# A change to a kernel

A Trainium2 kernel in raw Bass. Each change is traced through the code before it is run; then its result is given, and at the end why.

## The inputs

From the reference program:

~~~python
D_MODEL = 1024
BATCH = 1
SEQ = 1024
DEPTH = 1
CHUNK = 64
Q_BLOCK = 128
EPS = 1e-6
POOL_WIDTH = D_MODEL // 4
POOL_WINDOWS = (2, 4, 8, 16)
POOL_GROUPS = len(POOL_WINDOWS)
POOL_GROUP = POOL_WIDTH // POOL_GROUPS
GLA_WIDTH = D_MODEL // 4
GLA_HEADS = 4
GLA_HEAD_DIM = GLA_WIDTH // GLA_HEADS
GLA_GATE_RANK = 16
GLA_TAU = 16.0
FOX_WIDTH = D_MODEL - POOL_WIDTH - GLA_WIDTH
FOX_HEAD_DIM = 64
FOX_HEADS = FOX_WIDTH // FOX_HEAD_DIM
D_FF = ((-(-8 * D_MODEL // 3)) + 255) // 256 * 256
IN_SIZES = (POOL_WIDTH,
            GLA_WIDTH, GLA_WIDTH, GLA_WIDTH, GLA_WIDTH,
            GLA_GATE_RANK,
            FOX_WIDTH, FOX_WIDTH, FOX_WIDTH,
            FOX_HEADS)
IN_WIDTH = sum(IN_SIZES)
CTX_LEN = 256
GRID_W = 64
N_MIXERS = 3
N_ATTN = (DEPTH + 2) // N_MIXERS
N_FNET = (DEPTH + 1) // N_MIXERS
N_RWKV = DEPTH // N_MIXERS
NORM_EPS = 1e-6
DA_HEADS = 8
DA_HEAD_DIM = D_MODEL // DA_HEADS // 2
ROPE_BASE = 10000.0
SUBLN_EPS = 1e-5
FN_GROUPS = 8
def setup_inputs(seed=0):
    out = dict(first_inputs(seed))
    for name, value in second_inputs(seed + 1).items():
        if name != "x":
            out[name + "_2"] = value
    return out
def setup_inputs(seed=0):
    import zlib
    import numpy as np
    out = dict(_drawn_inputs(seed))
    spreads = {}
    factors = {'ln1': 3.414,
     'b_a': 3.943,
     'gla_gn': 8.0,
     'ln2': 4.226,
     'ln_f': 2.736,
     'ctx_2': 4.021,
     'c_ctx_2': 2.996,
     'norm_gain_2': 8.0,
     'ada_b_2': 3.912,
     'final_gain_2': 7.858,
     'da_lam_q_2': 8.0,
     'da_lam_k_2': 8.0,
     'da_subln_gain_2': 22.206}
    for name, (base, spread) in spreads.items():
        noise = np.random.default_rng([zlib.crc32(name.encode()), seed]).standard_normal(out[name].shape)
        drawn = base * np.exp(spread * noise) if base else spread * noise
        out[name] = jnp.asarray(drawn.astype(out[name].dtype))
    for name, factor in factors.items():
        out[name] = (out[name] * factor).astype(out[name].dtype)
    return out
~~~

## The kernel

This version passes the check below. Parts that the changes do not touch are left out, as marked.

~~~python
import math
from collections import namedtuple
from contextlib import ExitStack
import numpy as np
import concourse.bass as bass
from concourse import mybir
F32 = mybir.dt.float32
F32R = mybir.dt.float32r
U32 = mybir.dt.uint32
ACT = mybir.ActivationFunctionType
ALU = mybir.AluOpType
AX = mybir.AxisListType
P = 128
D = 1024
KT = D // P
SEQ = 1024
NT = SEQ // P
HALF = SEQ // 2
CTX = 256
NKEY = SEQ + CTX
# ... lines 21 to 23 left out
D_FF = 2816
ADA_TILES = 3 * D // P
FT = D_FF // P
# ... lines 27 to 46 left out
def next_place(nc):
    return (nc.sbuf_base + 31) // 32 * 32
# ... lines 49 to 51 left out
        self.hh = self.sb("h_hi", [P, KT, SEQ], F32R)
        self.hl_at = next_place(nc)
        self.hl = self.sb("h_lo", [P, KT, SEQ], F32R)
        self.wh_at = next_place(nc)
        self.wh = self.sb("w_hi", [P, 2, D], F32R)
        at = self.wl_at = nc.sbuf_base
        self.wl = self.sb("w_lo", [P, 2, D], F32R)
# ... lines 59 to 79 left out
        self.core, self.name, self.stack = core, name, ExitStack()
# ... lines 81 to 89 left out
class Weights:
    def __init__(self, ph, core, bufs, last, pieces, raws=2):
        self.in_place = raws == 0
        self.raw = core.wraw if self.in_place else ph.sb("w_raw", [P, raws, D], F32)
        self.raw_of = [b % max(raws, 1) if raws else b for b in range(2)]
        self.core, self.bufs, self.last, self.pieces = core, bufs, last, pieces
        self.loaded = [ph.sem(f"w_loaded{b}") for b in range(2)]
        self.hi = [ph.sem(f"w_hi{b}") for b in range(2)]
        self.lo = [ph.sem(f"w_lo{b}") for b in range(2)]
        self.piece_done = ph.sem("piece_done")
# ... lines 100 to 118 left out
        before = [x for x in range(c) if self.bufs[x] == b]
# ... lines 120 to 149 left out
        last = pe.matmul(out, wl, rh, start=False, stop=(k == KT - 1))
# ... lines 151 to 155 left out
    def done(self, i, p):
# ... lines 157 to 191 left out
    def __init__(self, ph, core, y, hi, lo, groups, width, gain, bias=None, first_bank=0, slots=None, tmp=None):
        self.core, self.y, self.hi_t, self.lo_t = core, y, hi, lo
# ... lines 194 to 235 left out
class MixerWeights:
# ... lines 237 to 239 left out
        self.core = core
        self.loaded = [ph.sem(f"w_loaded{b}") for b in range(2)]
        self.hi = [ph.sem(f"w_hi{b}") for b in range(2)]
        self.lo = [ph.sem(f"w_lo{b}") for b in range(2)]
        self.piece_done = ph.sem("piece_done")
    def front(self, f):
        return (f + 1) % 2, f // 2, max(2 * f - 2, 0)
    def pair(self, i, c, first=False):
# ... lines 248 to 253 left out
    def done(self, i, p):
        return i * self.PAIR_PIECES + self.FRONT_PIECES + p + 1
    def pool_done(self, m):
        return 4 * self.PAIR_PIECES + self.FRONT_PIECES + m + 1
# ... lines 258 to 262 left out
    def round_hi(self, act, tile):
        b, use, _ = tile
        act.wait_ge(self.loaded[b], use * 16 + 16)
        act.activation(self.core.wh[:, b, :], self.core.wraw[:, b, :], ACT.Copy).then_inc(self.hi[b], 1)
    def subtract_lo(self, pool, tile):
        b, use, _ = tile
        pool.wait_ge(self.hi[b], use + 1)
        pool.tensor_tensor(self.core.wl[:, b, :], self.core.wraw[:, b, :], self.core.wh[:, b, :].bitcast(F32),
                           ALU.subtract).then_inc(self.lo[b], 1)
# ... lines 272 to 274 left out
    def contract(self, pe, tile, out, at, k):
# ... lines 276 to 280 left out
        last = pe.matmul(out, wl, rh, start=False, stop=(k == KT - 1))
        if k == KT - 1:
            last.then_inc(self.piece_done, 1)
def mixers(core, mix, mix_at, gates):
    nc, d, ps = core.nc, core.d, core.ps
    PAIRS, UNITS = 4, 16
    SLOTS, PIECE_BANK, O_BANK, FIRST_BANKS = 32, 7, 6, (6, 7)
    COUNT = [0, 0, 0, 3, 5, 1, 1, 1, 5, 1, 1, 1, 1, 1, 1, 2, 1, 1, 1, 1, 4, 1, 1, 1, 5, 2, 2, 2, 2, 0, 0, 0]
    FIRST_IN_SLOT = {4: 5, 8: 2}
    assert len(COUNT) == SLOTS and sum(COUNT) == 6 * KT
    units = [[(u // KT, u % KT) for u in range(sum(COUNT[:t]), sum(COUNT[:t + 1]))] for t in range(SLOTS)]
    ends = {t: p for t in range(SLOTS) for p, k in units[t] if k == KT - 1}
    assert len(ends) == 6
    pool_units = {t: [(u // KT, u % KT) for u in range(4 * (t - 2), 4 * (t - 1))] for t in range(2, 10)}
    POOL_COPY, POOL_MIX, POOL_SCALE = (4, 6, 8, 10), (16, 18, 29, 30), (17, 19, 30, 31)
# ... lines 296 to 301 stand in the diff
        v_hi_part = lambda j: v_parts[:, 4 * j:4 * j + 4, 0:4:3, :]
# ... lines 303 to 305 left out
        small_at = next_place(nc)
# ... lines 307 to 310 left out
        pt = [ph.sb(n, [P, 2, HALF], F32R) for n in ("pt_hi", "pt_lo")]
# ... lines 312 to 324 left out
        row = 4 * SEQ
        over = lambda name, shape, at, dt=F32: nc.alloc_sbuf_tensor_at(name, shape, dt, offset=at)
# ... lines 327 to 360 left out
        ws = MixerWeights(ph, core)
# ... lines 362 to 371 left out
        s_arg, s_exp, s_prod, s_tm, s_tev = (pg.sem(n) for n in ("exp_args", "exps", "products", "turned", "turned_copied"))
# ... lines 373 to 379 stand in the diff
        slot_of = lambda g, kt: kt % 3 if g else kt % 2
# ... lines 381 to 392 left out
        with nc.Block() as block:
            @block.sync
            def _(sync):
# ... lines 396 to 416 left out
                with sync.Fori(0, PAIRS - 1) as i:
                    for c in range(3):
                        ws.load(sync, ws.pair(i + 1, c), d["w_in"][14 + 3 * i + c, :, :])
                for j in range(2):
# ... lines 421 to 426 stand in the diff
                def normalise_second():
# ... lines 428 to 441 left out
                def pooled(c):
# ... lines 443 to 446 left out
                    pool.sem_inc(s_pooled, 1)
                def body(i, more):
                    for slot in range(SLOTS):
                        h, qb = slot // 16, slot % 16
                        if more and slot in (0, 3, 11):
                            ws.subtract_lo(pool, ws.pair(i + 1, (0, 3, 11).index(slot)))
                        if not more and slot < 2:
                            ws.subtract_lo(pool, ws.pool(slot))
                        if qb < 8:
                            n = (qb + 1) * P
                            pool.wait_ge(s["recips"], i * UNITS + h * 8 + qb + 1)
                            pool.nop(nofuse=True)
                            pool.tensor_scalar(block_of(qb)[:, 0:n], block_of(qb)[:, 0:n], rs[:, qb % 2:qb % 2 + 1], 1.0,
                                               ALU.mult, ALU.mult).then_inc(s["scaled"], 1)
                        if more:
                            continue
                        if slot == 8:
                            pool.wait_ge(s_pool_c, 32)
                        if slot in (8, 9):
                            lag_sum(0, slot - 8)
                        if slot == 10:
                            pooled(0)
                        if slot in (11, 12, 13):
                            lag_sum(1, slot - 11)
                        if slot == 24:
                            pool.wait_ge(s["scaled"], 2 + (i + 1) * UNITS)
                            lag_sum(1, 3)
                            pooled(1)
                            for n in range(2):
                                ws.subtract_lo(pool, ws.behind(n))
# ... lines 477 to 480 left out
                pool.sem_inc(s["scaled"], 2)
# ... lines 482 to 495 left out
            def _(act):
# ... lines 497 to 579 left out
                def probs(i, h, qb):
# ... lines 581 to 591 left out
                def turned(i, h, g, kt):
# ... lines 593 to 595 left out
                    act.wait_ge(s["pv_done"], n + 3 - back(g, kt))
                    act.activation(turned_hi(g, kt)[:, c0:HALF], turn_bank(g, kt)[:, c0:HALF], ACT.Copy)\
                       .then_inc(s["pt_hi"], 1)
                def pool_copy(m):
                    act.wait_ge(ws.piece_done, ws.pool_done(m))
                    act.activation(u[:, m // 2, half(m)], ps[PIECE_BANK][:, :], ACT.Copy).then_inc(s_u, 1)
# ... lines 602 to 606 left out
                def body(i, more):
                    for slot in range(SLOTS):
# ... lines 609 to 625 left out
                        if j >= 8:
                            for kt in second_turns[j]:
# ... lines 628 to 636 stand in the diff
                            piece(i + 1, slot)
# ... lines 638 to 641 left out
                        if slot == 30:
                            act.wait_ge(s["pv_done"], nth_pt(i, 1, 1, 3) + 3)
                            v_hi(i + 1, 0)
                    if more:
                        act.wait_ge(s["pv_done"], nth_pt(i, 1, 1, 7) + 3)
                        v_hi(i + 1, 1)
                act.sem_inc(s["probs"], 2)
# ... lines 649 to 660 left out
                act.activation(ngr[:, :], cst, ACT.Copy).then_inc(s["consts_r"], 1)
# ... lines 662 to 717 left out
            def _(dve):
# ... lines 719 to 773 left out
                def gated(pr):
                    for n in range(2):
                        yo = mix[:, 2 + pr, half(n)]
                        dve.wait_ge(s_rs, 4 * pr + n + 3)
                        dve.scalar_tensor_tensor(yo, ob[:, half(n)], core.cols[:, C_GN + pr:C_GN + pr + 1], rst[:, half(n)],
                                                 ALU.mult, ALU.mult).then_inc(s_y, 1)
                        dve.wait_ge(s_y, 4 * pr + 2 * n + 1)
                        dve.tensor_tensor(yo, yo, part(pr, 3)[:, half(n)], ALU.mult).then_inc(s_y, 1)
# ... lines 782 to 817 left out
                def maxes(i, h, qb):
                    dve.wait_ge(s["scored"], i * UNITS + h * 8 + qb + 1)
                    at = 1024 * (qb % 2)
                    dve.tensor_reduce(nm[:, qb % 2:qb % 2 + 1], core.psum[:, at:at + (qb + 1) * P], AX.X, ALU.max,
                                      negate=True).then_inc(s["maxed"], 1)
                def recip(i, h, qb):
                    dve.wait_ge(s["probs"], i * UNITS + h * 8 + qb + 3)
                    dve.reciprocal(rs[:, qb % 2:qb % 2 + 1], rs[:, qb % 2:qb % 2 + 1]).then_inc(s["recips"], 1)
                def turned(i, h, g, kt):
                    n = nth_pt(i, h, g, kt)
                    c0 = max(kt - 4 * g, 0) * P
                    dve.wait_ge(s["pt_hi"], n + 1)
                    dve.tensor_tensor(turned_lo(g, kt)[:, c0:HALF], turn_bank(g, kt)[:, c0:HALF],
                                      turned_hi(g, kt)[:, c0:HALF].bitcast(F32), ALU.subtract).then_inc(s["pt_lo"], 1)
                def output(i, h, g):
                    dve.wait_ge(s["pv_done"], nth_pt(i, h, g, nkt[g] - 1) + 3)
                    r, rest = slice(h * DH, (h + 1) * DH), slice((1 - h) * DH, (2 - h) * DH)
                    out = mix[r, 4 + i, g * HALF:(g + 1) * HALF]
                    dve.tensor_copy(out, ps[O_BANK][rest, :]).then_inc(s["o_rest"], 1)
                    dve.wait_ge(s["o_rest"], i * 4 + h * 2 + g + 1)
                    dve.tensor_tensor(out, ps[O_BANK][r, :], out, ALU.add).then_inc(s["o_read"], 1)
                def body(i, more):
                    for slot in range(SLOTS):
                        h, j = slot // 16, slot % 16
                        if slot == 16:
                            output(i, 0, 1)
                        if j < 8:
                            maxes(i, h, j)
                            if j:
                                recip(i, h, j - 1)
                        if j == 8:
                            recip(i, h, 7)
                            output(i, h, 0)
                        if 4 <= j < 8:
                            turned(i, h, 0, j - 4)
# ... lines 853 to 858 stand in the diff
                            gate_rows(i + 1, h)
                        if slot in (24, 25):
                            q_lo(i + 1, slot - 24)
                        if slot in (26, 27):
# ... lines 863 to 872 stand in the diff
                dve.sem_inc(s["pt_lo"], 2)
                dve.sem_inc(s["o_read"], 1)
# ... lines 875 to 941 left out
            def _(pe):
                pe.sem_inc(s["pt_turned"], 12)
                pe.sem_inc(s["pv_done"], 2)
# ... lines 945 to 1086 left out
                def body(i, more):
# ... lines 1088 to 1155 left out
                pe.wait_ge(s["consts_r"], 1)
# ... lines 1157 to 1164 stand in the diff
        self.fhi, self.flo, self.whi, self.wlo, self.wlo_dve = (
            ph.sem(n) for n in ("feat_hi", "feat_lo", "row_hi", "row_lo", "row_lo_dve"))
# ... lines 1167 to 1183 stand in the diff
    def pool(self, pool):
        for k in self.ON_POOL:
            self.row_rest(pool, k).then_inc(self.wlo, 1)
    def dve(self, dve):
# ... lines 1188 to 1200 stand in the diff
            for c in range(2):
# ... lines 1202 to 1206 left out
    def wait_row(self, pe, k):
        if k in self.ON_DVE:
            pe.wait_ge(self.wlo_dve, self.ON_DVE.index(k) + 1)
        else:
            pe.wait_ge(self.wlo, self.ON_POOL.index(k) + 1)
# ... lines 1212 to 1219 stand in the diff
        rows = [k for k in self.ORDER if k not in self.EARLY]
# ... lines 1221 to 1227 stand in the diff
        for j in js:
            k = self.ORDER[j]
            if j == 0:
                pe.wait_ge(self.read, t - 1)
            if t == 2 and k in self.EARLY:
# ... lines 1233 to 1239 left out
        self.core, self.rows, self.hi_t, self.lo_t, self.tmp, self.gain, self.bias = core, rows, hi, lo, tmp, gain, bias
# ... lines 1241 to 1278 left out
class QuadrantProducts:
    ORDER = ("p1", "p6", "p5", "p7", "p2", "p3", "p4")
    FROM_T = {"p5": 1, "p6": 2, "p7": 3, "p4": 4}
    BANK = {"p1": 0, "p2": 0, "p6": 1, "p7": 2, "p4": 2, "p5": 3, "p3": 3}
    FIRST = ("p1", "p6", "p5", "p7")
# ... lines 1284 to 1290 stand in the diff
        slots = {"p1": (80, 82), "p6": (84, 86), "p5": (88, 90), "p7": (92, 94)}
        hi_at = {q: mix_at + 1024 * a for q, (a, _) in slots.items()}
        lo_at = {q: mix_at + 1024 * b for q, (_, b) in slots.items()}
        for n, q in enumerate(("p2", "p3", "p4")):
            hi_at[q], lo_at[q] = core.wh_at + 2048 * n, core.wl_at + 2048 * n
        self.w_hi = {q: place(f"gu_{q}_hi", [P, HALF], hi_at[q], F32R) for q in self.ORDER}
        self.w_lo = {q: place(f"gu_{q}_lo", [P, HALF], lo_at[q], F32R) for q in self.ORDER}
# ... lines 1298 to 1300 left out
        self.raw = place("gu_w_next", [P, 2, D], mix_at + 96 * 1024)
# ... lines 1302 to 1310 left out
        self.s_raw = {q: place(f"gu_{n}_whole", [P, 4, HALF], mix_at + (40 + 16 * j) * 1024)
                      for j, (n, q) in enumerate((("s1", "p5"), ("s2", "p6"), ("s4", "p3")))}
        quadrant = lambda t, k: tuple(x[:, 4 * k:4 * k + 4, t * HALF:(t + 1) * HALF] for x in (core.hh, core.hl))
        self.a = {q: (x[0][:, :, :], x[1][:, :, :]) for q, x in S.items()}
        self.a.update(p1=quadrant(0, 0), p2=quadrant(0, 1), p4=quadrant(1, 1), p7=quadrant(1, 0))
# ... lines 1316 to 1323 left out
    def prepared(self, what):
        return self.PREPARED.index(what) + 1
# ... lines 1326 to 1330 left out
    def store_first(self, sync, i):
        if isinstance(i, int) and i == 0:
            sync.wait_ge(self.s["prepared"], self.prepared("hid1"))
        else:
            sync.wait_ge(self.s["summed"], self.summed(i, "hid1"))
        sync.dma_start(self.hid_dram[i, :, 0:HALF], self.hid[:, 0:HALF]).then_inc(self.s["stored1"], 16)
    def store_second(self, sync, i):
        if isinstance(i, int) and i == 0:
            sync.wait_ge(self.s["prepared"], self.prepared("hid2"))
        else:
            sync.wait_ge(self.s["summed"], self.summed(i, "hid2"))
        sync.dma_start(self.hid_dram[i, :, HALF:SEQ], self.hid[:, HALF:SEQ]).then_inc(self.s["stored2"], 16)
    def sums_of_weights(self, dve, i):
        s = self.s
        dve.wait_ge(s["loaded"], 32 * i)
        dve.tensor_tensor(self.t_raw["p5"][:, :], self.b12, self.b11, ALU.subtract).then_inc(s["t"], 1)
        dve.wait_ge(s["t"], 4 * (i - 1) + 1)
        dve.tensor_tensor(self.t_raw["p6"][:, :], self.b22, self.t_raw["p5"][:, :], ALU.subtract).then_inc(s["t"], 1)
        dve.tensor_tensor(self.t_raw["p7"][:, :], self.b22, self.b12, ALU.subtract).then_inc(s["t"], 1)
        dve.wait_ge(s["t"], 4 * (i - 1) + 2)
        if not (isinstance(i, int) and i == 1):
            dve.wait_ge(s["lo"], 7 * (i - 1))
        dve.tensor_tensor(self.t_raw["p4"][:, :], self.b21, self.t_raw["p6"][:, :], ALU.subtract).then_inc(s["t"], 1)
# ... lines 1354 to 1363 left out
    def rest_w(self, pool, i, q):
        src = self.plain[q] if q in self.plain else self.t_raw[q][:, :]
        pool.wait_ge(self.s["hi"], self.nth(i, q))
        if q not in self.plain:
            pool.wait_ge(self.s["t"], 4 * i)
        pool.tensor_tensor(self.w_lo[q][:, :], src, self.w_hi[q][:, :].bitcast(F32), ALU.subtract).then_inc(self.s["lo"], 1)
# ... lines 1370 to 1372 left out
        first = isinstance(i, int) and i == 1
# ... lines 1374 to 1415 left out
    def add_p7(self, dve, i):
        dve.wait_ge(self.s["summed"], self.summed(i, "v"))
        dve.wait_ge(self.s["done"], self.nth(i, "p7"))
        dve.tensor_tensor(self.v[:, :], self.core.ps[2][:, :], self.v[:, :], ALU.add).then_inc(self.s["summed"], 1)
    def first_half(self, dve, i):
        o = self.hid[:, 0:HALF]
        dve.wait_ge(self.s["stored1"], 16 * i)
        dve.wait_ge(self.s["done"], self.nth(i, "p3"))
# ... lines 1424 to 1427 left out
    def gate_of_second(self, dve, i):
        dve.wait_ge(self.s["stored2"], 16 * i)
        dve.wait_ge(self.s["done"], self.nth(i, "p4"))
# ... lines 1431 to 1437 left out
def second_half(core, ph, pg, pd, mix, mix_at, hid, hid_at):
    nc, d, ps = core.nc, core.d, core.ps
    row = 4 * SEQ
# ... lines 1441 to 1443 left out
    over = lambda name, shape, at, dt=F32: nc.alloc_sbuf_tensor_at(name, shape, dt, offset=at)
    sq = ph.sb("sq", [P, D], F32)
# ... lines 1446 to 1454 stand in the diff
    ctx_tmp = over("ctx_tmp", [P, 2, CTX], hid_at + 20 * row)
    ada = over("gu_ada_w", [P, D], mix_at)
    prod = over("gu_ada_product", [P, D], mix_at + row)
    cond = over("gu_cond", [P, 2, D], mix_at + 2 * row)
    ctx_junk = over("ctx_squares", [P, D], mix_at + 4 * row)
    hc_made = [over(n, [P, KT, CTX], mix_at + (4 + 2 * j) * row, F32R) for j, n in enumerate(("ctx_made_hi", "ctx_made_lo"))]
    y0 = over("down_y", [P, 4, D], mix_at)
    raw_at = mix_at + 4 * row
    raw = over("down_w_raw", [P, 2, D], raw_at)
    a_hi = over("down_a_hi", [P, 2, HALF], mix_at + 6 * row, F32R)
    a_lo = over("down_a_lo", [P, 2, HALF], mix_at + 7 * row, F32R)
    lnf = over("down_ln_f", [P, D], core.hl_at + 7 * row)
# ... lines 1467 to 1481 left out
    ws = Weights(pg, core, [0, 1], [1, 3], 4, raws=0)
    hid_dram = nc.dram_tensor("kept_hid", (FT, P, SEQ), F32, kind="Internal").ap()
    qp = QuadrantProducts(pg, core, lambda name, shape, at, dt=F32: over(name, shape, at, dt), mix_at, hid_dram)
    token_rows = lambda t: y[:, t, :].rearrange("p (k n) -> p k n", k=KT)
    whole_of = lambda ts, k: y[:, ts, :].rearrange("p t (k n) -> p t k n", k=KT)[:, :, 4 * k:4 * k + 4, :]
    whole11, whole12, whole21, whole22 = (whole_of(slice(4 * t, 4 * t + 4), k) for t in range(2) for k in range(2))
    by_token_tile = lambda ap: ap.rearrange("p k (t n) -> p t k n", t=4)
    s_whole = pg.sem("h_whole")
    s_cond, s_ada, s_ada_done, s_mods, s_gate_st = (pg.sem(n) for n in ("cond", "ada_loaded", "ada_done", "mods", "gate_stored"))
    S_HI_COND, MODS_DONE, GATE_DONE = 5, 2, 3
    s_cx, s_css, s_cms, s_ct, s_chi, s_clo, s_hc_st, s_hc = (
        pg.sem(f"ctx_{n}") for n in ("loaded", "squares_and_root", "means_and_rows", "turned", "hi", "whole_and_lo", "kept",
# ... lines 1494 to 1498 left out
    loaded = [pd.sem(f"w_loaded{b}") for b in range(2)]
    whi, wlo, ahi, alo, mm = (pd.sem(n) for n in ("w_hi", "w_lo", "act_hi", "act_lo", "mm"))
    s_x1 = [pd.sem(f"x{t}") for t in range(NT)]
    s_row, s_add, s_ss2, s_ms2, s_rt2, s_rec = (
        pd.sem(n) for n in ("row", "added", "squares", "means", "roots", "inverse"))
    s_t, s_sum = pd.sem("scaled"), pd.sem("summed")
# ... lines 1505 to 1509 left out
    LAST_TILE = FT - 1
    tiles = lambda g: range(4 * g, 4 * g + 4)
    nothing = lambda _: None
    def rounds(eng, g, body, stages=()):
        first = len(stages) if g else 1
        for i in range(first):
            body(i, i == 0, False)
            if g:
                stages[i](eng)
        with eng.Fori(first, FT // 2 - 1) as i:
            body(i, False, False)
        body(FT // 2 - 1, False, True)
    def load_feature(sync, g, n, b):
        sync.dma_start(feat[:, b, :], hid_dram[n, :, g * HALF:(g + 1) * HALF]).then_inc(loaded[b], 16)
    def sync_program(sync):
# ... lines 1525 to 1536 left out
        def tile(i, last=False):
# ... lines 1538 to 1541 left out
            if isinstance(i, int) and i == 1:
                sync.wait_ge(qp.s["prepared"], qp.prepared("s3_lo"))
                sync.dma_start(cond[:, :, :], d["cond"].partition_broadcast(P)).then_inc(s_cond, 16)
# ... lines 1545 to 1562 left out
        for b in range(2):
            sync.dma_start(raw[:, b, :], d["w_down"][b, :, :]).then_inc(loaded[b], 16)
        sync.wait_ge(qp.s["lo"], qp.nth(LAST_TILE, "p3"))
        sync.wait_ge(qp.s["stored1"], 16 * LAST_TILE)
        for b in range(2):
            load_feature(sync, 0, b, b)
# ... lines 1569 to 1591 stand in the diff
                sync.dma_start(d["gate_row"].rearrange("(k p) -> p k", p=P), core.mods[:, 16:24, 0],
                               allow_slow_non_contiguous=True).then_inc(s_gate_st, 16)
            def load_x1(_):
                sync.wait_ge(ahi, FT + 4)
                sync.wait_ge(alo, FT + 4)
# ... lines 1597 to 1603 left out
    def pool_program(pool):
# ... lines 1605 to 1612 left out
        def whole_rows(t):
            pool.wait_ge(s_st[t // 2], 32)
            pool.wait_ge(tr.lo, KT * (t + 1))
# ... lines 1616 to 1621 stand in the diff
                load_x(t + 2)
# ... lines 1623 to 1628 stand in the diff
        def rest_s(q, n):
# ... lines 1630 to 1640 stand in the diff
        with pool.Fori(2, LAST_TILE) as i:
            qp.rest_w(pool, i, "p3")
            qp.rest_w(pool, i, "p4")
            for q in qp.ORDER[:5]:
                qp.rest_w(pool, i + 1, q)
        qp.rest_w(pool, LAST_TILE, "p3")
        qp.rest_w(pool, LAST_TILE, "p4")
        pool.sem_inc(wlo, 2)
        for g in range(2):
            def body(i, first, last):
                for b in range(2):
                    hi, lo = weights(g, first, last, b)
                    pool.wait_ge(whi, g * FT + 2 * i + b + 1)
                    pool.tensor_tensor(lo, raw[:, b, :], hi.bitcast(F32), ALU.subtract).then_inc(wlo, 1)
            def x3_first(pool):
                pool.wait_ge(ahi, FT + 8)
                pool.wait_ge(alo, FT + 8)
# ... lines 1658 to 1664 left out
    def features(g, last, b):
        a = last_a if g and last else (a_hi, a_lo)
        return a[0][:, b, :], a[1][:, b, :]
# ... lines 1668 to 1679 left out
    def act_program(act):
# ... lines 1681 to 1692 left out
        def silu(p):
            act.wait_ge(ws.piece_done, first_done(p))
            act.activation(qp.hid[:, p * HALF:(p + 1) * HALF], ps[p][:, :], ACT.Silu).then_inc(qp.s["evicted"], 1)
        def round_s(q, src):
            act.activation(qp.a[q][0], src, ACT.Copy).then_inc(qp.s["s_hi"], 1)
        qp.round_w(act, 1, "p1")
        for q in qp.ORDER[1:4]:
            qp.round_w(act, 1, q)
# ... lines 1701 to 1713 stand in the diff
                qp.silu_of_second(act, i - 1)
            qp.round_w(act, i, "p3")
            qp.round_w(act, i, "p4")
            qp.copy_p1(act, i)
            if not (isinstance(i, int) and i == LAST_TILE):
# ... lines 1719 to 1726 left out
        def cond_silu(act):
            act.wait_ge(s_cond, 16)
            act.activation(cond[:, :, :], cond[:, :, :], ACT.Silu).then_inc(qp.s["s_hi"], 1)
# ... lines 1730 to 1764 left out
        for g in range(2):
            def body(i, first, last):
                for b in range(2):
                    n = g * FT + 2 * i + b
                    if g == 0 and first:
                        continue
                    act.wait_ge(loaded[b], (g * (FT // 2) + i) * 32 + 32)
                    if not (g and last):
                        act.wait_ge(mm, n + 1)
                    act.activation(weights(g, first, last, b)[0], raw[:, b, :], ACT.Copy).then_inc(whi, 1)
                    act.activation(features(g, last, b)[0], feat[:, b, :], ACT.Copy).then_inc(ahi, 1)
# ... lines 1776 to 1789 left out
    def scaled(dve, t):
# ... lines 1791 to 1816 left out
    def dve_program(dve):
        dve.sem_inc(s_ada_done, 2)
# ... lines 1819 to 1824 left out
        for t in range(NT):
# ... lines 1826 to 1836 left out
            if t == 1:
                tr.dve(dve, 0)
            if t > 0:
                tr.dve(dve, t)
        qp.sums_of_weights(dve, 1)
        def modulate(i):
            dve.wait_ge(s_ada, i * 16 + 16)
            for j in range(2):
                dve.wait_ge(s_ada_done, 2 * i + j + 2)
                dve.scalar_tensor_tensor(prod[:, :], ada[:, :], 1.0, cond[:, j, :], ALU.mult, ALU.mult,
                                         accum_out=core.mods[:, i, j:j + 1]).then_inc(s_ada_done, 1)
        def gated(p):
            dve.wait_ge(qp.s["evicted"], p + 1)
            dve.wait_ge(ws.piece_done, first_done(p + 2))
            o = qp.hid[:, p * HALF:(p + 1) * HALF]
            dve.tensor_tensor(o, ps[2 + p][:, :], o, ALU.mult).then_inc(qp.s["prepared"], 1)
        def rest(g, n, b, last=False):
            hi, lo = features(g, last, b)
            dve.wait_ge(ahi, g * FT + n + 1)
            dve.tensor_tensor(lo, feat[:, b, :], hi.bitcast(F32), ALU.subtract).then_inc(alo, 1)
        def sum_of_tokens(behind, out, a, b, op=ALU.subtract):
            dve.wait_ge(qp.s["prepared"], qp.prepared(behind))
            dve.tensor_tensor(out, a, b, op).then_inc(qp.s["prepared"], 1)
        s1, s2, s4 = (by_token_tile(qp.s_raw[q][:, :, :]) for q in ("p5", "p6", "p3"))
        dve.wait_ge(s_st[NT // 2 - 1], 32)
        dve.wait_ge(tr.lo, KT * NT)
# ... lines 1863 to 1882 stand in the diff
                qp.gate_of_second(dve, i - 1)
                qp.second_half(dve, i - 1)
                if isinstance(i, int) and i == 2:
                    dve.wait_ge(qp.s["s_hi"], S_HI_COND)
# ... lines 1887 to 1951 left out
        for g in range(2):
            def body(i, first, last):
                for b in range(2):
                    if not (g == 0 and first):
                        rest(g, 2 * i + b, b, last)
                    if g and first and b == 0:
                        for t in tiles(0):
                            add(dve, t)
# ... lines 1960 to 1966 left out
    def pe_program(pe):
        ws.start_pieces(pe)
        op.pe_first(pe)
        first, second = range(0, 4), range(4, KT)
# ... lines 1971 to 1998 left out
        def tile(i):
            for q in qp.ORDER:
                if isinstance(i, int) and i == 1:
                    if q == "p1":
                        pe.wait_ge(qp.s["evicted"], 1)
                    if q == "p6":
                        pe.wait_ge(qp.s["evicted"], 2)
                        pe.wait_ge(qp.s["prepared"], qp.prepared("s2_lo"))
                    if q == "p5":
                        pe.wait_ge(qp.s["s_lo_pool"], 1)
                        pe.wait_ge(qp.s["prepared"], qp.prepared("hid2"))
                    if q == "p7":
                        pe.wait_ge(qp.s["prepared"], qp.prepared("s3_lo"))
                    if q == "p3":
                        pe.wait_ge(qp.s["s_lo_pool"], 2)
                qp.product(pe, i, q)
        tile(1)
        with pe.Fori(2, CTX_AT) as i:
            tile(i)
# ... lines 2018 to 2025 left out
        pe.sem_inc(mm, 2)
# ... lines 2027 to 2035 left out
        for g in range(2):
            def body(i, first, last):
                if g and last:
                    for t in range(4):
                        if t == 3:
                            pe.wait_ge(s_add, 6)
                            for k in range(4):
                                turn.pe(pe, 0, k)
                        for b in range(2):
                            if t == 0:
                                pe.wait_ge(wlo, 2 * FT + b + 1)
                                pe.wait_ge(alo, 2 * FT + b - 1)
                            done = products(g, t, b, False, True)
                        done.then_inc(s_sum, 1)
                    return
                for b in range(2):
                    n = g * FT + 2 * i + b
                    pe.wait_ge(wlo, n + 3)
                    pe.wait_ge(alo, n + 1)
                    for t in (0, 2, 3, 1) if first and b == 0 and g == 0 else range(4):
                        if g == 0 and first and b == 0 and t == 0:
                            pe.wait_ge(qp.s["evicted"], qp.evicted(LAST_TILE, "silu1"))
                            pe.wait_ge(qp.s["summed"], qp.summed(LAST_TILE, "u"))
                        if g == 0 and first and b == 0 and t == 1:
                            pe.wait_ge(qp.s["summed"], qp.summed(LAST_TILE, "c21"))
                        if g and first and b == 0:
                            pe.wait_ge(s_add, t + 1)
                        done = products(g, t, b, first, last)
                        if last and b and t < 3:
                            done.then_inc(s_sum, 1)
                    done.then_inc(mm, 1)
# ... lines 2067 to 2096 left out
class HeadWeights:
# ... lines 2098 to 2101 left out
        self.core = core
        self.loaded = [ph.sem(f"w_loaded{b}") for b in range(2)]
        self.hi = [ph.sem(f"w_hi{b}") for b in range(2)]
        self.lo = [ph.sem(f"w_lo{b}") for b in range(2)]
        self.piece_done = ph.sem("piece_done")
    def nth(self, h, c):
        return {"q": 2 * h, "z": 2 * h + 1, "k": 2 * h + 1, "v": 2 * h}[c]
    def done(self, h, p):
# ... lines 2110 to 2136 left out
        last = pe.matmul(out, wl, rh, start=False, stop=(k == KT - 1))
        if k == KT - 1:
            last.then_inc(self.piece_done, 1)
def differential_attention(core, ph, mix_at, lead):
# ... lines 2141 to 2147 left out
    TURN_BANK, O_BANK, SS_BANK, VT_BANK = (7, 6, 5), (0, 3), (4, 7), (4, 2, 6)
# ... lines 2149 to 2165 left out
    if True:
# ... lines 2167 to 2174 left out
        p1 = place("probs_1", [P, NKEY], 113)
# ... lines 2176 to 2187 left out
        ws = HeadWeights(ph, core)
# ... lines 2189 to 2243 left out
        with nc.Block() as block:
# ... lines 2245 to 2361 left out
                    pool.tensor_tensor(out_lo[k], out_raw[k], out_hi[k].bitcast(F32), ALU.subtract).then_inc(so["w_lo"], 1)
# ... lines 2363 to 2382 left out
                pool.sem_inc(s["scaled"], 2)
# ... lines 2384 to 2632 left out
            def _(dve):
                lead.dve(dve)
                dve.sem_inc(s["comb"], 1)
                dve.sem_inc(s["pt_lo"], TURNS)
# ... lines 2637 to 2687 left out
                def gated(h, g):
                    c = 2 * h + g
                    dve.wait_ge(s["rstd"], c + 1)
                    dve.wait_ge(s["z_done"], 2 * h + 2)
                    dve.scalar_tensor_tensor(rt[:, :], ob[:, :], core.subg[:, 0:1], rt[:, :], ALU.mult, ALU.mult)\
                       .then_inc(s["o_step"], 1)
                    dve.wait_ge(s["o_step"], c + 2)
                    dve.tensor_tensor(rt[:, :], rt[:, :], zs[:, g * HALF:(g + 1) * HALF], ALU.mult).then_inc(s["o_ready"], 1)
# ... lines 2696 to 2833 left out
                def row(t, n, o):
# ... lines 2835 to 2861 left out
                pe.sem_inc(s["pt_turned"], STEPS)
                pe.sem_inc(s["pv_done"], TURNS)
# ... lines 2864 to 3070 left out
def program(nc, d):
    with ExitStack() as ctx:
        core = Core(nc, ctx, d)
        with ExitStack() as first:
            mix_at = next_place(nc)
            mix = first.enter_context(nc.sbuf_tensor("mix", [P, KT, SEQ], F32))
            with ExitStack() as rows:
                gate_rows = rows.enter_context(nc.sbuf_tensor("gate_rows", [P, SEQ], F32))
                mixers(core, mix, mix_at, gate_rows)
            core.clear_semaphores()
            hid_at = next_place(nc)
            hid = first.enter_context(nc.sbuf_tensor("hid", [P, FT, SEQ], F32))
            with Phase(core, "wo") as po, Phase(core, "gu") as pg, Phase(core, "down") as pd, Phase(core, "diff") as ph:
                lead = second_half(core, po, pg, pd, mix, mix_at, hid, hid_at)
# ... lines 3085 to 3165 left out
~~~

## The check

Each version is built for the chip and then run in the instruction-level simulator with its race detector on. The run must end, and the outputs must be finite and agree with the reference within bounds. A version can fail by a data race, a semaphore race, a deadlock, NaN or inf, wrong values, a read of memory that it has not written, or a refusal by the build. The simulator fills memory that was never written with NaN and refuses most reads of bytes that still belong to an earlier tile.

## Change 1, to the kernel above

~~~diff
--- before.py
+++ after.py
@@ -296,6 +296,7 @@
     with Phase(core, "fox") as ph, Phase(core, "gla") as pg, Phase(core, "gate") as pa, Phase(core, "in") as pi:
         qk_at = next_place(nc)
         qk = GatedScores(ph)
+        next_rows = nc.alloc_sbuf_tensor_at("wo_w_next", [P, KT, D], F32, offset=mix_at + 4 * KT * SEQ)
         v_at = next_place(nc)
         v = ph.sb("v_hi_lo", [P, 2 * SEQ], F32R)
         v_parts = v[:, :].rearrange("p (t q m) -> p t q m", t=NT, q=4)
@@ -373,7 +374,7 @@
         s_am, s_aev, s_kv, s_st = (pg.sem(n) for n in ("att_mm", "att_masked", "kv_mm", "state_step"))
         s_om, s_oev, s_sm, s_rs, s_y = (pg.sem(n) for n in ("o_mm", "o_act", "squares_mm", "rstd", "y_step"))
         names = ("parts gates_hi gate_rows k_copied consts_r staged q_hi k_hi q_done k_done v_turned v_hi v_done f_rows "
-                 "scored maxed probs recips scaled pt_turned pt_hi pt_lo pv_done o_rest o_read feat_hi")
+                 "scored maxed probs recips scaled pt_turned pt_hi pt_lo pv_done o_rest o_read feat_hi w_o_loaded")
         s = {n: ph.sem(n) for n in names.split()}
         nkt = (4, 8)
         third_of = lambda g, kt: g == 1 and kt % 3 == 2
@@ -421,6 +422,10 @@
                     ws.load(sync, ws.pool(j), d["w_in"][1 + j, :, :])
                 for j in range(2):
                     ws.load(sync, ws.behind(j), d["w_o"][RowProjection.EARLY[j], :, :])
+                sync.wait_ge(s["scored"], PAIRS * UNITS)
+                for k in RowProjection.LOADED_BEFORE:
+                    sync.dma_start(next_rows[:, k, :], d["w_o"][k, :, :]).then_inc(s["w_o_loaded"], 16)
+                sync.wait_ge(s["w_o_loaded"], 16 * len(RowProjection.LOADED_BEFORE))
             @block.gpsimd
             def _(pool):
                 step = Steps(pool, s_pool)
@@ -628,9 +633,10 @@
                                 turned(i, h, 1, kt)
                         if not more and slot in (11, 14):
                             ws.round_hi(act, ws.behind((11, 14).index(slot)))
-                        if not more and slot == SLOTS - 1:
-                            for k in RowProjection.EARLY:
-                                act.activation(core.hh[:, k, :], mix[:, k, :], ACT.Copy).then_inc(s["feat_hi"], 1)
+                        if not more and slot in (25, 27):
+                            k = RowProjection.EARLY[(slot - 25) // 2]
+                            act.wait_ge(ws.piece_done, ws.pool_done(3))
+                            act.activation(core.hh[:, k, :], mix[:, k, :], ACT.Copy).then_inc(s["feat_hi"], 1)
                         if not more:
                             continue
                         if j != 4:
@@ -853,6 +859,11 @@
                         if j >= 8:
                             for kt in second_turns[j]:
                                 turned(i, h, 1, kt)
+                        if not more and slot in (26, 28):
+                            n = (slot - 26) // 2
+                            k = RowProjection.EARLY[n]
+                            dve.wait_ge(s["feat_hi"], n + 1)
+                            dve.tensor_tensor(core.hl[:, k, :], mix[:, k, :], core.hh[:, k, :].bitcast(F32), ALU.subtract)
                         if not more:
                             continue
                         if j == 13:
@@ -863,10 +874,6 @@
                             k_lo(i + 1, slot - 26)
                         if slot == 30:
                             v_lo(i + 1, 0)
-                    if not more:
-                        k = RowProjection.EARLY[0]
-                        dve.wait_ge(s["feat_hi"], 1)
-                        dve.tensor_tensor(core.hl[:, k, :], mix[:, k, :], core.hh[:, k, :].bitcast(F32), ALU.subtract)
                     output(i, 1, 1)
                     if more:
                         v_lo(i + 1, 1)
@@ -1157,8 +1164,9 @@
                 pe.wait_ge(s_rs, 6)
                 pairs(pe, body)
 class RowProjection:
-    EARLY, ORDER, LATE, ON_DVE = (2, 3), (4, 5, 6, 0, 1, 7, 2, 3), (4, 5, 6, 0, 1, 7), (4, 6)
-    ON_POOL = (5, 0, 1, 7, 2, 3)
+    EARLY, ORDER, LATE, ON_DVE = (2, 3), (4, 5, 6, 1, 7, 0, 2, 3), (4, 5, 6, 1, 7, 0), (4, 6)
+    ON_POOL = (5, 1, 7, 0, 2, 3)
+    LOADED_BEFORE = (4, 5, 6, 1, 7, 2, 3)
     def __init__(self, ph, core, feat, w_src, raw, wh, wl):
         self.core, self.feat, self.w_src, self.raw, self.wh, self.wl = core, feat, w_src, raw, wh, wl
         self.loaded = [ph.sem(f"row_loaded{k}") for k in range(KT)]
@@ -1167,17 +1175,17 @@
         self.early, self.mm, self.read = ph.sem("early_mm"), ph.sem("tile_mm"), ph.sem("tile_read")
     def sync(self, sync):
         for k in self.ORDER:
-            sync.dma_start(self.raw[:, k, :], self.w_src[k, :, :]).then_inc(self.loaded[k], 16)
+            if k in self.LOADED_BEFORE:
+                sync.sem_inc(self.loaded[k], 16)
+            else:
+                sync.dma_start(self.raw[:, k, :], self.w_src[k, :, :]).then_inc(self.loaded[k], 16)
     def act(self, act):
-        def features(n):
-            for k in self.LATE[3 * n:3 * n + 3]:
+        for k in self.ORDER:
+            if k in self.LATE:
                 act.activation(self.core.hh[:, k, :], self.feat[:, k, :], ACT.Copy).then_inc(self.fhi, 1)
-        features(0)
-        for n, k in enumerate(self.ORDER):
-            act.wait_ge(self.loaded[k], 16)
+            if k not in self.LOADED_BEFORE:
+                act.wait_ge(self.loaded[k], 16)
             act.activation(self.wh[:, k, :], self.raw[:, k, :], ACT.Copy).then_inc(self.whi, 1)
-            if n == 0:
-                features(1)
     def row_rest(self, eng, k):
         eng.wait_ge(self.whi, self.ORDER.index(k) + 1)
         return eng.tensor_tensor(self.wl[:, k, :], self.raw[:, k, :], self.wh[:, k, :].bitcast(F32), ALU.subtract)
@@ -1188,13 +1196,11 @@
         def feature(k):
             dve.tensor_tensor(self.core.hl[:, k, :], self.feat[:, k, :], self.core.hh[:, k, :].bitcast(F32),
                               ALU.subtract).then_inc(self.flo, 1)
-        feature(self.EARLY[1])
         for n, k in enumerate(self.LATE):
             dve.wait_ge(self.fhi, n + 1)
             feature(k)
-            if n == 2:
-                self.row_rest(dve, self.ON_DVE[0]).then_inc(self.wlo_dve, 1)
-        self.row_rest(dve, self.ON_DVE[1]).then_inc(self.wlo_dve, 1)
+            if k in self.ON_DVE:
+                self.row_rest(dve, k).then_inc(self.wlo_dve, 1)
     def products(self, pe, t, k, hi, lo, start, stop):
         c0 = t * P
         for f, w, m in ((self.core.hh, hi, 0), (self.core.hh, lo, 1), (self.core.hl, hi, 2)):
@@ -1212,8 +1218,6 @@
     def pe_first(self, pe):
         for n, k in enumerate(self.EARLY):
             b = 1 - n
-            if n == 1:
-                pe.wait_ge(self.flo, 1)
             for t in range(2):
                 last = self.products(pe, t, k, self.core.wh[:, b, :], self.core.wl[:, b, :], n == 0, False)
         last.then_inc(self.early, 1)
@@ -1221,7 +1225,7 @@
         for k in rows:
             self.wait_row(pe, k)
             if k in self.LATE:
-                pe.wait_ge(self.flo, self.LATE.index(k) + 2)
+                pe.wait_ge(self.flo, self.LATE.index(k) + 1)
             for t in range(2):
                 self.products(pe, t, k, self.wh[:, k, :], self.wl[:, k, :], False, k == rows[-1])
     def pe_tile(self, pe, t, js):
@@ -1284,7 +1288,7 @@
     PARTS = 4
     SUMMED = ("u", "v", "c22", "up1", "hid1", "c21", "hid2")
     EVICTED = ("p1", "silu1", "silu2")
-    PREPARED = ("h7", "s1", "s2", "s4", "s3", "hid1", "s2_lo", "hid2", "s3_lo")
+    PREPARED = ("h7", "s3", "s2", "s1", "s2_lo", "hid1", "s4", "hid2", "s3_lo")
     def __init__(self, ph, core, place, mix_at, hid_dram):
         self.core, self.hid_dram = core, hid_dram
         at = core.wh_at
@@ -1446,9 +1450,9 @@
     ss = ph.sb("ss", [P, NT], F32)
     ssc = pg.sb("ctx_ss", [P, 2], F32)
     ss2 = pd.sb("ss", [P, 2, NT], F32)
-    w_hi = over("wo_w_all_hi", [P, KT, D], hid_at, F32R)
-    w_lo = over("wo_w_all_lo", [P, KT, D], hid_at + 8 * row, F32R)
-    w_raw = over("wo_w_whole", [P, KT, D], hid_at + 8 * row)
+    w_hi = over("wo_w_all_hi", [P, KT, D], hid_at + 8 * row, F32R)
+    w_lo = over("wo_w_all_lo", [P, KT, D], hid_at, F32R)
+    w_raw = over("wo_w_whole", [P, KT, D], hid_at)
     x = over("wo_x", [P, 2, D], hid_at + 18 * row)
     yn = over("wo_y", [P, 2, D], hid_at + 20 * row)
     ctx = over("ctx_rows", [P, 2, D], hid_at + 20 * row)
@@ -1569,23 +1573,26 @@
         sync.wait_ge(s_ada_done, 2 * ADA_TILES + 2)
         for t in range(4):
             sync.dma_start(y0[:, t, :], d["x1"][t, :, :]).then_inc(s_x1[t], 16)
-        qp.store_first(sync, LAST_TILE)
-        qp.store_second(sync, LAST_TILE)
-        sync.wait_ge(qp.s["done"], 7 * LAST_TILE)
-        sync.wait_ge(qp.s["stored1"], 16 * FT)
-        sync.wait_ge(qp.s["stored2"], 16 * FT)
-        sync.dma_start(lnf[:, :], d["ln_f"].partition_broadcast(P)).then_inc(s_row, 16)
         for g in range(2):
             def body(i, first, last):
-                if g == 0 and first:
-                    return
+                if g == 0 and last:
+                    sync.wait_ge(qp.s["stored1"], 16 * FT)
+                    sync.wait_ge(qp.s["stored2"], 16 * FT)
                 for b in range(2):
                     sync.wait_ge(wlo, g * FT + 2 * i + b + 1)
                     sync.dma_start(raw[:, b, :], d["w_down"][2 * i + b, :, :]).then_inc(loaded[b], 16)
                     sync.wait_ge(alo, g * FT + 2 * i + b - 1)
                     load_feature(sync, g, 2 * i + b, b)
             if g == 0:
-                rounds(sync, g, body)
+                body(1, False, False)
+                qp.store_first(sync, LAST_TILE)
+                qp.store_second(sync, LAST_TILE)
+                body(2, False, False)
+                sync.wait_ge(qp.s["done"], 7 * LAST_TILE)
+                sync.dma_start(lnf[:, :], d["ln_f"].partition_broadcast(P)).then_inc(s_row, 16)
+                with sync.Fori(3, FT // 2 - 1) as i:
+                    body(i, False, False)
+                body(FT // 2 - 1, False, True)
                 continue
             def store_gate(_):
                 sync.wait_ge(s_mods, GATE_DONE)
@@ -1616,6 +1623,9 @@
             o = slice(t * P, (t + 1) * P)
             pool.tensor_tensor(token_rows(t), core.hh[:, :, o].bitcast(F32), core.hl[:, :, o].bitcast(F32), ALU.add)\
                 .then_inc(s_whole, 1)
+        def difference(t, n):
+            pool.wait_ge(s_whole, n)
+            pool.tensor_tensor(whole11[:, t - 4], whole11[:, t - 4], whole21[:, t - 4], ALU.subtract).then_inc(s_whole, 1)
         for t in range(NT):
             pool.wait_ge(op.read, t + 1)
             if t + 2 < NT:
@@ -1623,6 +1633,8 @@
             pool.dma_start(d["x1"][t, :, :], y[:, t, :]).then_inc(s_st[t // 2], 16)
             if t >= 2:
                 whole_rows(t - 2)
+            if t >= 6:
+                difference(t - 2, 2 * t - 7)
         whole_rows(6)
         for q in qp.ORDER[:3]:
             qp.rest_w(pool, 1, q)
@@ -1630,11 +1642,11 @@
             pool.wait_ge(qp.s["s_hi"], n)
             pool.tensor_tensor(qp.a[q][1], qp.s_raw[q][:, :, :], qp.a[q][0].bitcast(F32), ALU.subtract)\
                 .then_inc(qp.s["s_lo_pool"], 1)
-        pool.wait_ge(qp.s["prepared"], qp.prepared("s2"))
+        qp.rest_w(pool, 1, "p7")
         rest_s("p5", 2)
-        for q in ("p7", "p2", "p3"):
+        for q in ("p2", "p3"):
             qp.rest_w(pool, 1, q)
-        rest_s("p3", 3)
+        rest_s("p3", 4)
         qp.rest_w(pool, 1, "p4")
         for q in qp.ORDER[:5]:
             qp.rest_w(pool, 2, q)
@@ -1701,13 +1713,13 @@
         silu(0)
         act.wait_ge(qp.s["prepared"], qp.prepared("s2"))
         round_s("p6", qp.s_raw["p6"][:, :, :])
+        act.wait_ge(qp.s["prepared"], qp.prepared("s1"))
         round_s("p5", qp.s_raw["p5"][:, :, :])
+        silu(1)
+        act.wait_ge(ws.piece_done, 8)
+        act.activation(by_token_tile(qp.a["p7"][0]), whole11, ACT.Copy).then_inc(qp.s["s_hi"], 1)
         act.wait_ge(qp.s["prepared"], qp.prepared("s4"))
         round_s("p3", qp.s_raw["p3"][:, :, :])
-        silu(1)
-        act.wait_ge(qp.s["prepared"], qp.prepared("s3"))
-        act.wait_ge(ws.piece_done, 8)
-        act.activation(by_token_tile(qp.a["p7"][0]), whole11, ACT.Copy).then_inc(qp.s["s_hi"], 1)
         qp.round_w(act, 1, "p2")
         def tile(i, between=nothing):
             if not (isinstance(i, int) and i == 1):
@@ -1863,20 +1875,19 @@
         o = slice((NT - 1) * P, NT * P)
         dve.tensor_tensor(token_rows(NT - 1), core.hh[:, :, o].bitcast(F32), core.hl[:, :, o].bitcast(F32), ALU.add)\
            .then_inc(qp.s["prepared"], 1)
-        dve.wait_ge(s_whole, NT - 1)
-        sum_of_tokens("h7", s1, whole21, whole22, ALU.add)
-        sum_of_tokens("s1", s2, s1, whole11)
-        sum_of_tokens("s2", s4, whole12, s2)
-        sum_of_tokens("s2", whole11, whole11, whole21)
-        gated(0)
+        dve.wait_ge(s_whole, NT + 1)
+        sum_of_tokens("h7", whole11[:, 2:4], whole11[:, 2:4], whole21[:, 2:4])
+        sum_of_tokens("s3", s2, whole22, whole11)
+        sum_of_tokens("s3", s1, whole21, whole22, ALU.add)
         def rest_s(q, src, n):
             dve.wait_ge(qp.s["s_hi"], n)
             dve.tensor_tensor(by_token_tile(qp.a[q][1]), src, by_token_tile(qp.a[q][0].bitcast(F32)), ALU.subtract)\
                .then_inc(qp.s["prepared"], 1)
-        dve.wait_ge(qp.s["prepared"], qp.prepared("s3"))
         rest_s("p6", s2, 1)
+        gated(0)
+        sum_of_tokens("s2", s4, whole12, s2)
         gated(1)
-        rest_s("p7", whole11, 4)
+        rest_s("p7", whole11, 3)
         def tile(i, between=nothing):
             first, last = (isinstance(i, int) and i == n for n in (1, LAST_TILE))
             if not first:
~~~

### Trace

1. Inventory, in diff order.
- Mixers: `next_rows` alias at `mix_at + 32 KiB`; semaphore `w_o_loaded`; seven early DMAs of `w_o` rows.
- ACT slots 25/27 write `core.hh` rows 2, 3; DVE slots 26/28 write `core.hl` rows 2, 3; the old slot-31 and after-loop forms go.
- `RowProjection`: new ORDER, LATE, ON_POOL; `loaded` incremented by hand; `flo` loses one count.
- `PREPARED` reordered; `w_hi` and `w_lo`/`w_raw` swap places.
- Sync: last hid stores and `lnf` move into rounds.
- Pool: `difference`, s_whole up to 9; rest of p7 reordered.
- ACT: rounding order p6, p5, p7, p3. DVE: s3, s2, s1, s2_lo, hid1, s4, hid2, s3_lo.

2. Early row loads. Row k lies at mix_at + 32 + 4k KiB. `mix` is 32 KiB, so row 0 is `gate_rows` and is not in `LOADED_BEFORE`. Rows 1 to 7 cover +36 to +64 KiB, starting at `qk_at`. The wait is `scored >= 64`; the last block in `maxes` is 3*16+8+7+1 = 64, so all scores have finished. The size of `GatedScores` and its overlays is left out, so whether 28 KiB stays clear of `v` cannot be settled. The final wait is 7*16 = 112 over all DMAs on `w_o_loaded`, a full count, so no partial completion satisfies it. `hid_at` is the same place after `mix`, so `w_raw` at `hid_at` holds the rows.

3. Early features. Does PE still read `core.hh` at slot 25? Pool units run in slots 2 to 9, 32 units, four pieces; `act.wait_ge(ws.piece_done, ws.pool_done(3))` closes that. DVE's `hl` writes come after `feat_hi` 1 and 2, which follow the same wait. Could it deadlock? DVE slot 26 needs ACT slot 25, which needs turns and products of its slot or earlier and the pool pieces of slots 2 to 9; likewise 28 and 27. No cycle shows. The reader of `hl` is in a later block, as it was for EARLY[0].

4. `RowProjection`. ACT emits fhi in the order 4,5,6,1,7,0, and whi in ORDER. DVE waits `n + 1` on fhi, and `row_rest` waits for ORDER index + 1. flo after LATE[n] is n+1, matching `index(k) + 1`. ON_POOL order is the emission order, so `wlo` indices agree. Unloaded row 0 keeps its wait on `loaded[0]`. In-place `wl` over `raw` is protected by whi. Any hidden wait on `flo` is not printed.

5. Pool differences. Loop t = 6: whole_rows(4) makes s_whole 5, `difference(4, 5)` makes it 6. Loop t = 7: whole_rows(5) makes 7, `difference(5, 7)` makes 8. whole_rows(6) makes 9 = NT + 1. DVE handles `[:, 2:4]` after h7. Rows 0 and 1 of `y` were already stored (s_st[0] = 32). Arithmetic: s3 = 11-21, s2 = 22-s3 = 21+22-11, s1 = 21+22, s4 = 12-s2: the same values as before.

6. `PREPARED` counts: h7 1, s3 2, s2 3, s1 4, s2_lo 5, hid1 6, s4 7, hid2 8, s3_lo 9. The DVE issue order gives exactly these. s_hi: p6 1, p5 2, p7 3, p3 4; the waits `rest_s("p7", whole11, 3)` and pool `rest_s("p3", 4)` agree.

7. Sync tail. body(1), stores, body(2), then `done` and `lnf`, Fori 3 to 9, body(10): every round from 1 to 10 runs. Features of tile 21 are loaded in body(10) of g = 0, behind `stored1 >= 16 * FT`. body(1) needs wlo 3, whi and alo from down-phase engines; those need `loaded` from the first loads, and tile 21's hid store depends on `summed`, not on sync. PE's first products wait for `summed` of the last tile, which DVE makes without the store of that tile. No cycle in the printed lines.

8. The moved s4. DVE now issues:
`rest_s("p6", s2, 1)`, `gated(0)`, `sum_of_tokens("s2", s4, whole12, s2)`.
The rest writes `qp.a["p6"][1]`. Does that alias `s2`, which s4 still reads? The layout S is left out, so the space is counted. Raw sums are 4*512*4 = 8 KiB each at mix_at + 40, 56 and 72 KiB. Weight slots take 80 to 96, `gu_w_next` 96 to 112; `mix` plus `hid` end at 120. The first 32 KiB appear to be `y`: `cond` is loaded to mix_at + 8 KiB only after s3_lo, the last read of `whole11`. Six 8 KiB parts (hi and lo of p5, p6, p3) therefore need 48 KiB, and 32 to 80 is exactly 48. The raw buffers stand at the second half of each 16 KiB pair, so each lo part has to lie on its raw. The old pool line `pool.wait_ge(qp.s["prepared"], qp.prepared("s2"))` before `rest_s("p5", 2)` fits this too: s2 used to read s1, which the rest overwrote.

9. Consequence. The old code computed s4 before s2's rest. Now `s2` bytes are overwritten by s2_lo (count 5), and s4 waits only for count 3. `gated(0)` between them waits for `evicted` 1 and `piece_done`; ACT's `silu(0)` precedes the p6 rounding, so neither wait implies that s2_lo has completed. The Trainium skill's Vector page states that the drain between DVE operations does not make a same-engine read-after-write safe without a semaphore, though an intervening operation removed the stale read on the chip. That intervening operation is no recorded ordering. The write of s2_lo and the read for s4 are thus unordered for a race detector. Even if ordered, s4 would be 12 minus a rounding rest instead of 12 minus s2, grossly wrong.

10. Other overwritten sources: p5's rest on pool runs after s_hi 2, and s1 is no longer read by s2 or s4, so that removal is harmless. p3's rest follows s_hi 4. `whole11` goes to hh/hl quadrants, separate bytes, after `piece_done` 8.

11. Weighing. The s2 overwrite before s4 occurs on every schedule, provided S is laid out as the space count implies. It is met first as an unordered write and read of the same bytes on DVE; the wrong p3 operand would come later as bad values. The qk extent is only an unseen risk. The forecast is a data race, with wrong values as the alternative.

Verdict before the run: it fails with a data race (chance of passing: 14 in 100).

### Result

The version read memory that it had not written, or went out of bounds.

~~~text
RuntimeError: Attempt to read data for sbuf tensor wo_w_whole_3796 (id: 71) accessed memory that's potentially conflicting with
  - wo_w_next_50 (line 299, 
~~~

## Trying a fix

The message says that a read through `wo_w_whole_3796` (id 71) met bytes of `wo_w_next_50`, line 299; the rest of the list is cut. Change 1 loads seven rows through `next_rows` at `mix_at` + 32 KiB. `RowProjection` skips those loads and reads `raw`, a second tensor at `hid_at`, the same address. Equal addresses do not transfer ownership of the bytes. The repair must use one tensor for load and read, so `second_half` takes the mixers' handle; row 0 is then loaded through it too. Reloading would undo the change. The same slip likely stands where step 8 of the trace places it: s2's rest rewrites the bytes of `s2` through another tensor before s4 reads them. Computing s4 first, with a wait before the rest, mends that.

~~~diff
--- before.py
+++ after.py
@@ -297,5 +297,5 @@
         qk_at = next_place(nc)
         qk = GatedScores(ph)
-        next_rows = nc.alloc_sbuf_tensor_at("wo_w_next", [P, KT, D], F32, offset=mix_at + 4 * KT * SEQ)
+        next_rows = core.next_rows = nc.alloc_sbuf_tensor_at("wo_w_next", [P, KT, D], F32, offset=mix_at + 4 * KT * SEQ)
         v_at = next_place(nc)
         v = ph.sb("v_hi_lo", [P, 2 * SEQ], F32R)
@@ -1289,5 +1289,5 @@
     SUMMED = ("u", "v", "c22", "up1", "hid1", "c21", "hid2")
     EVICTED = ("p1", "silu1", "silu2")
-    PREPARED = ("h7", "s3", "s2", "s1", "s2_lo", "hid1", "s4", "hid2", "s3_lo")
+    PREPARED = ("h7", "s3", "s2", "s1", "s4", "s2_lo", "hid1", "hid2", "s3_lo")
     def __init__(self, ph, core, place, mix_at, hid_dram):
         self.core, self.hid_dram = core, hid_dram
@@ -1453,5 +1453,5 @@
     w_hi = over("wo_w_all_hi", [P, KT, D], hid_at + 8 * row, F32R)
     w_lo = over("wo_w_all_lo", [P, KT, D], hid_at, F32R)
-    w_raw = over("wo_w_whole", [P, KT, D], hid_at)
+    w_raw = core.next_rows
     x = over("wo_x", [P, 2, D], hid_at + 18 * row)
     yn = over("wo_y", [P, 2, D], hid_at + 20 * row)
@@ -1884,7 +1884,8 @@
             dve.tensor_tensor(by_token_tile(qp.a[q][1]), src, by_token_tile(qp.a[q][0].bitcast(F32)), ALU.subtract)\
                .then_inc(qp.s["prepared"], 1)
+        sum_of_tokens("s2", s4, whole12, s2)
+        dve.wait_ge(qp.s["prepared"], qp.prepared("s4"))
         rest_s("p6", s2, 1)
         gated(0)
-        sum_of_tokens("s2", s4, whole12, s2)
         gated(1)
         rest_s("p7", whole11, 3)
~~~

One handle now loads and reads all eight rows, at an unchanged address. The `prepared` counts become s4 5, s2_lo 6, hid1 7, hid2 8 and s3_lo 9, in issue order, and s4 needs only s2, so no cycle arises. The main risks are left-out overlays in the mixers under the 28 KiB of early rows, and the moved loads and stores of the last hidden tile, which the first fault hid. A pass is more likely than not. Chance of passing: 66 in 100.

The patched version passed the check.

The run confirms that one handle for load and read is accepted, and that the reordered DVE sums pass; it was not run on a chip. The handle hunk changes no address, so it only quiets the check. The s4 hunk rests on a guess at the left-out layout `S`, and no run tested it alone. The try calls the fault at s4 the same slip, but it is another kind: for `w_raw` the bytes are still the loaded rows under another name, while at s4 the value itself would have been replaced. It delays p6's rest until s4 completes, giving up the change's place for s4 after `gated(0)`. The early loads stay.

## Why change 1 failed

The deciding rule comes from the check's text: most reads of bytes that still belong to an earlier tile are refused. Before the change every row's DMA wrote `self.raw[:, k, :]` through the same handle that `act` and `row_rest` read, so each row belonged to its reader's name.

By the code, a chip would read the loaded bytes: `sync.wait_ge(s["w_o_loaded"], 16 * len(RowProjection.LOADED_BEFORE))` waits for the full 112. This fault is therefore the checker's objection alone (not run on a chip).

The trace in hindsight. Step 2 went wrong. It found that "`hid_at` is the same place after `mix`, so `w_raw` at `hid_at` holds the rows" and stopped at the address, as if equal addresses made a valid handover. The diff already showed, for seven rows, a DMA replaced by a bare `sem_inc`, and a reader under another name.

Step 11 also misjudged the order: the projection reads `w_raw` before any token sums, so this refusal precedes the fault of steps 8 and 9.

That second fault stays likely, since no run met it: the patched version mends it together with the first. Its alias of the p6 low part with `s2` was inferred from a space count. Step 8 also gives `gu_w_next` 96 to 112 KiB, but `[P, 2, D]` in fp32 is 8 KiB, so it ends at 104; the count of the 32 to 80 KiB range does not use that end. If the alias holds, the misplaced s4 would give wrong operands on a chip too.

To carry over. When a change writes bytes through one overlay tensor, by a load or by an engine, check that every later read of those bytes uses the handle that wrote them. An equal address does not satisfy this simulator's ownership rule.
